# A change to a kernel

A Trainium2 kernel in raw Bass. Each change is traced through the code before it is run; then its result is given, and at the end why.

## The inputs

From the reference program:

~~~python
D_MODEL = 1024
BATCH = 1
SEQ = 512
DEPTH = 2
GRID_W = 64
CTX_LEN = 256
ROPE_BASE = 10000.0
Q_BLOCK = 128
EPS = 1e-6
MLA_HEADS = D_MODEL // 128
MLA_NOPE = 64
MLA_ROPE = 32
MLA_QK = MLA_NOPE + MLA_ROPE
MLA_V = 64
Q_LORA = 3 * D_MODEL // 8
KV_LORA = D_MODEL // 4
MLA_IN = Q_LORA + KV_LORA + MLA_ROPE
CONV_CH = D_MODEL // 2
CONV_K = 31
EVEN_IN = MLA_IN + 2 * CONV_CH
EVEN_OUT = MLA_HEADS * MLA_V + CONV_CH
RW_N = 64
RW_HEADS = D_MODEL // 128
RW_DIM = RW_HEADS * RW_N
DECAY_LORA = 64
ICLR_LORA = 64
GATE_LORA = 128
SHIFT_K = 3
RW_IN = 3 * RW_DIM + 2 * DECAY_LORA + 2 * ICLR_LORA + GATE_LORA
GN_EPS = 64e-5
NA_HEADS = D_MODEL // 128
NA_DIM = 64
WIN_H = 8
WIN_W = 16
NA_IN = 3 * NA_HEADS * NA_DIM
ODD_IN = RW_IN + NA_IN
ODD_OUT = RW_DIM + NA_HEADS * NA_DIM
N_EXPERTS = 16
D_EXPERT = D_MODEL
EC_FACTOR = 2
N_HEADS = 16
HEAD_DIM = D_MODEL // N_HEADS
HD = N_HEADS * HEAD_DIM
ROT_DIM = HEAD_DIM // 4
ROPE_THETA = 500000.0
N_KV_GROUPS = 2
CMP_LEN = 32
def setup_inputs(seed=0):
    out = dict(first_inputs(seed))
    for name, value in second_inputs(seed + 1).items():
        if name != "x":
            out[name + "_2"] = value
    return out
def setup_inputs(seed=0):
    import zlib
    import numpy as np
    out = dict(_drawn_inputs(seed))
    spreads = {}
    factors = {'norm1_g': 3.21,
     'mla_q_norm': 8.0,
     'mla_kv_norm': 7.194,
     'mla_q_g': 8.0,
     'mla_k_g': 8.0,
     'cv_dw_b': 5.405,
     'cv_ln_g': 4.174,
     'cv_ln_b': 8.0,
     'rw_w2': 4.635,
     'rw_k_k': 4.117,
     'rw_k_a': 3.308,
     'rw_r_k': 2.944,
     'rw_gn_g': 5.622,
     'rw_gn_b': 8.0,
     'na_q_g': 8.0,
     'na_k_g': 8.0,
     'na_rpb': 6.93,
     'a_norm_2': 4.938,
     'a_b_f_2': 2.942,
     'a_q_gain_2': 8.0,
     'a_k_gain_2': 7.623,
     'kv_norm_2': 8.0,
     'kc_pe_2': 8.0,
     'vc_pe_2': 63.198,
     'kc_gain_2': 8.0,
     'ks_gain_2': 8.0,
     'kw_gain_2': 8.0,
     'b_norm_2': 8.0,
     'b_b_gate_2': 49.39,
     'b_q_gain_2': 8.0,
     'f_norm_2': 2.744,
     'f_conv_b_2': 5.716}
    for name, (base, spread) in spreads.items():
        noise = np.random.default_rng([zlib.crc32(name.encode()), seed]).standard_normal(out[name].shape)
        drawn = base * np.exp(spread * noise) if base else spread * noise
        out[name] = __import__('jax').numpy.asarray(drawn.astype(out[name].dtype))
    for name, factor in factors.items():
        out[name] = (out[name] * factor).astype(out[name].dtype)
    return out
~~~

## The kernel

This version passes the check below. Parts that the changes do not touch are left out, as marked.

~~~python
from contextlib import ExitStack
import concourse.bass as bass
import numpy as np
from concourse import mybir
F32 = mybir.dt.float32
F32R = mybir.dt.float32r
I32 = mybir.dt.int32
ALU = mybir.AluOpType
ACT = mybir.ActivationFunctionType
AX_X = mybir.AxisListType.X
P = 128
D = 1024
KD = D // P
SEQ = 512
CTX = 256
LT = SEQ // P
CT = CTX // P
NT = LT + CT
TOK = SEQ + CTX
EPS = 1e-6
# ... lines 21 to 24 left out
    turn = 0
    LOW, HALF = 100, 70
    def __init__(self, nc):
        self.nc = nc
    def __enter__(self):
        self.ctx = ExitStack()
# ... lines 31 to 34 left out
    def sb(self, name, shape, dt=F32):
        return self.ctx.enter_context(self.nc.sbuf_tensor(f"{name}_{Stage.turn}", shape, dt))
    def ps(self, name, shape, dt=F32):
        return self.ctx.enter_context(self.nc.psum_tensor(f"{name}_{Stage.turn}", shape, dt))
    def sem(self, name):
        s = self.nc.alloc_semaphore(f"{name}_{Stage.turn}", num=self.next)
        self.next += 1
        self.sems.append(s)
        return s
    def block(self):
        self.ctx.enter_context(ExitStack())
        return self.ctx.enter_context(self.nc.Block(no_gpsimd_drain=True))
# ... lines 47 to 51 left out
    def __init__(self, eng, sem):
        self.eng, self.sem, self.n = eng, sem, 0
# ... lines 54 to 70 left out
def modulation(nc, cT, ada_w, ada_b, modT, gates, mod_dram, ident, first=(), rest=()):
    W, HK, NL, NP = 512, KD // 2, 4, 3
# ... lines 73 to 80 left out
        land = st.sb("ada_landing", [P, NL, HK, W])
        wh, wl = (st.sb(f"ada_{n}", [P, NP, HK, W], F32R) for n in ("hi", "lo"))
        mod = st.sb("mod", [2, 6 * D])
        bias = st.sb("ada_bias", [2, 6 * D])
# ... lines 85 to 185 left out
def norm_turn(nc, x, width, outT, segments, ident, keep=None, lowT=None):
    K = width // P
    tiles = [t for s in segments for t in range(s[0], s[0] + s[1])]
    n = len(tiles)
    t0 = tiles[0]
    with Stage(nc) as st:
        junk = st.sb("squares", [P, width])
        xn = keep if keep is not None else st.sb("normed", [P, n, width])
        ss = st.sb("sum_squares", [P, n])
        rms = st.sb("mean_square", [P, n])
        rt = st.sb("root", [P, n])
        rs = st.sb("inverse_root", [P, n])
        ps = [st.ps(f"turn_ps{i}", [P, 512]) for i in range(4)]
        squared = st.sem("squared")
        mean_ready = st.sem("mean_ready")
        root_ready = st.sem("root_ready")
# ... lines 202 to 212 left out
        def _(act):
            for i, t in enumerate(tiles):
                if i:
                    act.wait_ge(squared, i)
                nc.scalar.activation(junk[:, :], x[:, t, 0:width], ACT.Square, accum_out=ss[:, i:i + 1]) \
                    .then_inc(squared, 1)
            act.wait_ge(mean_ready, 1)
            nc.scalar.activation(rt[:, :], rms[:, :], ACT.Sqrt).then_inc(root_ready, 1)
            if lowT is not None:
                u = 0
                for first, count, gain, shift in segments:
                    for k in range(K):
# ... lines 225 to 228 left out
                        else:
                            ins = nc.scalar.activation(to, src, ACT.Identity, scale=gain[:, k:k + 1],
                                                       bias=shift[:, k:k + 1])
# ... lines 232 to 234 left out
        def _(dve):
            dve.wait_ge(squared, n)
            nc.vector.tensor_scalar(rms[:, :], ss[:, :], 1.0 / width, EPS, ALU.mult, ALU.add).then_inc(mean_ready, 1)
            dve.wait_ge(root_ready, 1)
            nc.vector.reciprocal(rs[:, :], rt[:, :]).then_inc(inv_ready, 1)
# ... lines 240 to 268 left out
        def _(pool):
            for u, (first, count, gain, shift, k) in enumerate(units if shifted else ()):
                pool.wait_ge(kept, u + 1)
                nc.gpsimd.tensor_scalar(lowT[:, k, first * P:(first + count) * P], part[:, u % 4, 0:count * P],
                                        shift[:, k:k + 1], None, ALU.add).then_inc(low_ready, 1)
        @block.tensor
        def _(pe):
            u = 0
            for first, count, gain, shift in segments:
                pe.wait_ge(normed, first - t0 + count)
                for k in range(K):
                    if u >= 4:
                        pe.wait_ge(kept, u - 3)
                    for j in range(count):
                        mm = nc.tensor.transpose(ps[u % 4][:, j * P:(j + 1) * P],
# ... lines 284 to 290 stand in the diff
    pieces = [(job, a, min(a + PW, job[2])) for job in jobs for a in range(0, job[2], PW)]
    whole_tiles = sorted({t for job in jobs for t in job[3]}) if whole is not None else []
    def units(piece):
        job, a, b = piece
        if job[0] == "tok":
            return [(t,) for t in job[3]]
        return [(f, r) for f in range(a // P, b // P) for r in job[3]]
    before = [sum(len(units(p)) for p in pieces[:c]) for c in range(len(pieces) + 1)]
    with Stage(nc) as st:
        land = st.sb("w_landing", [P, RING, K, PW])
        wh, wl = (st.sb(f"w_{n}", [P, RING, K, PW], F32R) for n in ("hi", "lo"))
        ps = [st.ps(f"lin_ps{i}", [P, 512]) for i in range(NB)]
        landed = [st.sem(f"w_landed{i}") for i in range(RING)]
        low_landed = [st.sem(f"low_landed{k}") for k in range(K if low_from is not None else 0)]
        beside_done = st.sem("beside_done")
# ... lines 306 to 314 left out
        def _(sp):
            for c, (job, a, b) in enumerate(pieces):
                if c >= RING:
                    sp.wait_ge(split, c - RING + 1)
                sp.dma_start(land[:, c % RING, :, 0:b - a], wv[:, :, job[1] + a:job[1] + b]).then_inc(landed[c % RING], 16)
        @block.gpsimd
        def _(pool):
            for k in range(len(low_landed)):
                pool.dma_start(hl[:, k, :], low_from[:, k, :]).then_inc(low_landed[k], 16)
            for dst, src in beside:
                pool.dma_start(dst, src).then_inc(beside_done, 16)
            if beside:
                pool.wait_ge(beside_done, 16 * len(beside))
# ... lines 328 to 359 left out
        def _(act):
            def hi_part(c):
                if c < len(pieces):
                    _, a, b = pieces[c]
                    act.wait_ge(landed[c % RING], 16 * (c // RING + 1))
                    if c >= RING:
                        act.wait_ge(summed, before[c - RING + 1])
# ... lines 367 to 375 left out
        def _(dve):
            chain = Chain(dve, chained)
            def lo_part(c):
                if c < len(pieces):
                    _, a, b = pieces[c]
                    dve.wait_ge(hi_ready, c + 1)
                    nc.vector.tensor_tensor(wl[:, c % RING, :, 0:b - a], land[:, c % RING, :, 0:b - a],
                                            wh[:, c % RING, :, 0:b - a].bitcast(F32), ALU.subtract).then_inc(split, 1)
            lo_part(0)
            for i, t in enumerate(whole_tiles):
                cols = slice(t * P, (t + 1) * P)
                dve.wait_ge(rows_hi, i + 1)
                nc.vector.tensor_tensor(hl[:, :, cols], whole[:, :, cols], hh[:, :, cols].bitcast(F32), ALU.subtract) \
                    .then_inc(rows_split, 1)
            for c in range(1, RING):
                lo_part(c)
            u = 0
            for c, piece in enumerate(pieces):
                job, a, b = piece
                for unit in units(piece):
                    dve.wait_ge(summed, u + 1)
                    if job[0] == "tok":
                        ins = job[4](ps[u % NB][:, 0:b - a], chain, *unit, a, b)
                    else:
                        ins = job[4](ps[u % NB][:, 0:unit[1][1] - unit[1][0]], chain, *unit)
# ... lines 401 to 406 stand in the diff
    chunks = [(job, g) for job in jobs for g in range(2)]
    with Stage(nc) as st:
        land = st.sb("w_landing", [P, NL, HK, 512])
        wh, wl = (st.sb(f"w_{n}", [P, NP, HK, 512], F32R) for n in ("hi", "lo"))
        ps = [[st.ps(f"lin_ps{i}_{t}", [P, 512]) for t in range(B)] for i in range(2)]
        landed = [st.sem(f"w_landed{i}") for i in range(NL)]
# ... lines 413 to 419 left out
        rows = [sum(len(j[2]) for j in jobs[:n]) for n in range(len(jobs) + 1)]
        @block.sync
        def _(sp):
            for c, ((c0, width, _, _), g) in enumerate(chunks):
                if c >= NL:
                    sp.wait_ge(split, c - NL + 1)
                sp.dma_start(land[:, c % NL, :, 0:width], wv[g][:, :, c0:c0 + width]).then_inc(landed[c % NL], 16)
        @block.tensor
        def _(pe):
            for c, ((c0, width, tiles, _), g) in enumerate(chunks):
                n = c // 2
                pe.wait_ge(split, c + 1)
                if n >= 2 and g == 0:
                    pe.wait_ge(kept, rows[n - 1])
# ... lines 434 to 444 left out
        def _(act):
            for c, ((c0, width, _, _), g) in enumerate(chunks):
                act.wait_ge(landed[c % NL], 16 * (c // NL + 1))
# ... lines 448 to 452 left out
        def _(dve):
# ... lines 454 to 459 left out
            def keep_rows(n):
                c0, width, tiles, keep = jobs[n]
                for i, t in enumerate(tiles):
                    if i < len(tiles) - 1:
                        dve.wait_ge(summed, rows[n] - n + i + 1)
                    else:
                        dve.wait_ge(used, 2 * n + 2)
                    keep(ps[n % 2][i][:, 0:width], chain, t).then_inc(kept, 1)
# ... lines 468 to 473 left out
def head_norm(nc, z, tiles, heads, dim, gain, pre=None, rope=None, scale=1.0):
    n = len(tiles)
    with Stage(nc) as st:
        sq = st.sb("squares", [P, n, heads, dim])
        ss = st.sb("sum_squares", [P, n, heads])
        rt = st.sb("root", [P, n, heads])
        assembled = st.sem("assembled")
        squared = st.sem("squared")
        mean_ready = st.sem("mean_ready")
        root_ready = st.sem("root_ready")
# ... lines 484 to 495 left out
        def _(act):
            if pre:
                act.wait_ge(assembled, 1)
            for i, t in enumerate(tiles):
                nc.scalar.activation(sq[:, i], z[:, t], ACT.Square).then_inc(squared, 1)
            act.wait_ge(mean_ready, 1)
            nc.scalar.activation(rt[:, :, :], ss[:, :, :], ACT.Sqrt).then_inc(root_ready, 1)
        @block.vector
        def _(dve):
# ... lines 505 to 522 left out
            if rope:
                rtiles, c0, halves, w, cos, sin = rope
                W = halves * 2 * w
# ... lines 526 to 544 left out
def turn(nc, jobs, ident, split=False):
# ... lines 546 to 623 left out
def attention(nc, units, ident, scale, dv=64, beside=()):
# ... lines 625 to 638 left out
        scored = st.sem("scored")
# ... lines 640 to 752 left out
def glu_padded(nc, a, gate, hp, pad):
    with Stage(nc) as st:
# ... lines 755 to 758 left out
        def _(act):
            nc.scalar.activation(gate, gate, ACT.Sigmoid).then_inc(sig, 1)
# ... lines 761 to 768 left out
def depthwise_steps(nc, hp, w, bias, acc):
    CK, CC = w.shape[2], hp.shape[1]
# ... lines 771 to 784 left out
def layer_norm_rows(nc, x, tiles, width):
    n = len(tiles)
    with Stage(nc) as st:
        stats = st.sb("stats", [P, n, 6])
        mv = st.sb("mean_var", [P, n, 2])
        rt = st.sb("root", [P, n])
        var_ready = st.sem("var_ready")
        root_ready = st.sem("root_ready")
# ... lines 793 to 795 left out
        def _(act):
            act.wait_ge(var_ready, 1)
            nc.scalar.activation(rt[:, :], rt[:, :], ACT.Sqrt).then_inc(root_ready, 1)
        @block.vector
        def _(dve):
            chain = Chain(dve, chained)
            for i, t in enumerate(tiles):
                last = nc.vector.bn_stats(stats[:, i, :], x[:, t, 0:width])
            chain(last)
            for i in range(n):
                last = nc.vector.bn_aggr(mv[:, i, :], stats[:, i, :])
            chain(last)
            nc.vector.tensor_scalar(rt[:, :], mv[:, :, 1], EPS, None, ALU.add).then_inc(var_ready, 1)
            dve.wait_ge(root_ready, 1)
# ... lines 810 to 813 left out
def silu_turn(nc, x, tiles, width, outT, gain, bias, ident):
    K = width // P
    groups = [tiles[i:i + 4] for i in range(0, len(tiles), 4)]
    with Stage(nc) as st:
# ... lines 818 to 821 left out
        jobs = [(k, g) for g in groups for k in range(K)]
# ... lines 823 to 831 left out
        def _(act):
            for u, (k, g) in enumerate(jobs):
                act.wait_ge(turned, u + 1)
                nc.scalar.activation(outT[:, k, g[0] * P:(g[-1] + 1) * P], ps[u % 4][:, 0:len(g) * P], ACT.Silu,
                                     bias=bias[:, k:k + 1], scale=gain[:, k:k + 1]).then_inc(kept, 1)
N_EXP = 16
def expert_rows(nt):
    LR = 2 * SEQ // N_EXP
    CR = 2 * CTX // N_EXP if nt > LT else 0
    return LR, CR, [(0, LT, 0, LR)] + ([(LT, CT, LR, LR + CR)] if CR else [])
def modulated_gains(nc, g, modT, part, gm):
    def steps(chain):
# ... lines 844 to 850 stand in the diff
    R = LR + CR
    RT = R if CR else P
    rows_of = [0] * LT + [1] * (nt - LT)
    NROW = 2 if CR else 1
    E = N_EXP
    HK, QK, NL, NP = KD // 2, KD // 4, 4, 3
    order = [(w, 0, q) for w in (w1, w3) for q in range(4)]
    for e in range(1, E):
        order += [(w1, e, q) for q in range(4)] + [(w3, e, q) for q in range(4)] + [(w2, e - 1, q) for q in range(4)]
    order += [(w2, E - 1, q) for q in range(4)]
    G1, GE = 8, 12
# ... lines 862 to 879 stand in the diff
        left = st.sb("left", [E, nt * P])
        topv = st.sb("top_values", [E, R])
        top8 = st.sb("top_index", [E, R], mybir.dt.uint32)
# ... lines 883 to 885 left out
        nT = st.sb("normedT", [P, KD, nt * P])
        with nc.sbuf_tensor(f"normed_rows_{i}", [P, nt, D], F32) as h:
            pass
        wl = [st.sb(f"w_lo{c}", [P, QK, D], F32R) for c in range(NP)]
        p1 = st.ps("gate_ps", [P, D])
        p3 = st.ps("up_ps", [P, D])
        py = st.ps("down_ps", [P, D])
# ... lines 893 to 902 stand in the diff
        a_turned, top_ready, top_turned = st.sem("affinity_turned"), st.sem("top_ready"), st.sem("top_turned")
        idx_ready = st.sem("tokens_ready")
        chained = st.sem("chained")
# ... lines 906 to 924 left out
        def _(sp):
            def load(g):
                w, e, q = order[g]
                if g >= NL:
                    sp.wait_ge(split, g - NL + 1)
# ... lines 930 to 939 stand in the diff
            for t in range(nt):
                sp.wait_ge(h_ready, t + 1)
                sp.dma_start(tile_rows(t, h_dram), h[:, t, :]).then_inc(h_stored, 16)
            for row, (t0, n, r0, r1) in enumerate(seqs):
                sp.dma_start(g2r[r0:r1, :], mod_dram[row, 5 * D:6 * D].partition_broadcast(r1 - r0)) \
                    .then_inc(g2_landed, 16)
            for t in range(nt):
                sp.dma_start(tile_rows(t, sum_dram), x[:, t, :]).then_inc(x_stored, 16)
            for g in range(NL, len(order)):
                load(g)
            sp.wait_ge(y_added, 16 * E)
            for t in range(nt):
                sp.dma_start(x[:, t, :], tile_rows(t, sum_dram)).then_inc(x_back, 16)
            sp.wait_ge(x_back, 16 * nt)
        @block.gpsimd
        def _(pool):
# ... lines 956 to 960 left out
            pool.wait_ge(h_stored, 16 * nt)
            gather(0)
            gather(1)
            pool.wait_ge(x_stored, 16 * nt)
# ... lines 965 to 971 left out
                nc.gpsimd.indirect_dma_start(out=sum_dram,
                                             out_offset=bass.IndirectOffsetOnAxis(ap=idx[:, e:e + 1], axis=0),
                                             in_=ys[e % 2], in_offset=None, compute_op=ALU.add).then_inc(y_added, 16)
# ... lines 975 to 980 stand in the diff
                    pe.wait_ge(n_kept, 2 * (t - 1))
                for k in range(KD):
# ... lines 983 to 995 stand in the diff
            mm.then_inc(a_turned, 1)
            pe.wait_ge(top_ready, 1)
            nc.tensor.transpose(misc[1][0:R, 0:E], topv[:, :], ident[0:E, 0:E])
            nc.tensor.transpose(misc[1][0:R, E:2 * E], topi[:, :], ident[0:E, 0:E]).then_inc(top_turned, 1)
            def turn_rows(e):
                pe.wait_ge(gathered[e % 2], 16 * (e // 2 + 1))
                for half in range(2):
                    for kk in range(HK):
                        k = half * HK + kk
                        mm = nc.tensor.transpose(misc[half][:, kk * R:(kk + 1) * R], rows[e % 2][:, k * P:(k + 1) * P],
                                                 ident[0:R, 0:R])
                    mm.then_inc(rows_turned, 1)
            def quarter(out, v, g):
                pe.wait_ge(split, g + 1)
                q, c = order[g][2], g % NP
                for kk in range(QK):
                    k = q * QK + kk
                    first, last = k == 0, k == KD - 1
                    for n in range(2):
                        cols = slice(n * 512, (n + 1) * 512)
                        nc.tensor.matmul(out[0:R, cols], v[0][:, k, :], wh[c][:, kk, cols], start=first, stop=False,
                                         skip_group_check=True)
                        nc.tensor.matmul(out[0:R, cols], v[0][:, k, :], wl[c][:, kk, cols], start=False, stop=False,
                                         skip_group_check=True)
# ... lines 1020 to 1057 left out
        def _(act):
            def hi_part(g):
                if g >= len(order):
                    return
                act.wait_ge(landed[g % NL], 16 * (g // NL + 1))
                if g >= NP:
                    act.wait_ge(used, g - NP + 1)
                nc.scalar.activation(wh[g % NP][:, :, :], land[g % NL][:, :, :], ACT.Copy).then_inc(hi_ready, 1)
# ... lines 1066 to 1069 left out
                                         ps[half][:, 0:HK * width].rearrange("p (k r) -> p k r", k=HK)[:, :, 0:R],
                                         ACT.Copy).then_inc(done, 1)
            def silu(e):
                act.wait_ge(used, (4 if e == 0 else G1 + (e - 1) * GE + 4))
# ... lines 1074 to 1091 stand in the diff
                hi_part(g)
            turned_hi(misc, R, xs[0], 0, rows_turned, xs_hi)
            for g in range(NP, G1):
                hi_part(g)
# ... lines 1096 to 1113 left out
        def _(dve):
# ... lines 1115 to 1117 left out
            def lo_part(g):
# ... lines 1119 to 1121 left out
                tt(wl[g % NP][:, :, :], land[g % NL][:, :, :], wh[g % NP][:, :, :].bitcast(F32), ALU.subtract) \
# ... lines 1123 to 1129 left out
            def hidden(e, used_up):
                dve.wait_ge(silu_ready, e + 1)
                dve.wait_ge(used, used_up)
                tt(hid[0:R, :], p3[0:R, :], hid[0:R, :], ALU.mult).then_inc(hid_ready, 1)
            def rows_out(e, used_up):
                dve.wait_ge(used, used_up)
                if e >= 2:
# ... lines 1137 to 1154 stand in the diff
            dve.wait_ge(scored, 1)
            chain(nc.vector.tensor_reduce(m[:, :], pl, AX_X, ALU.max))
            tt(ex[:, :, :], pl, m[:, :].unsqueeze(2).broadcast_to(wide), ALU.subtract).then_inc(ready, 1)
            dve.wait_ge(expd, 1)
            chain(nc.vector.tensor_reduce(s[:, :], ex[:, :, :], AX_X, ALU.add))
            chain(nc.vector.reciprocal(s[:, :], s[:, :]))
# ... lines 1161 to 1177 left out
            dve.wait_ge(h_stored, 16 * nt)
# ... lines 1179 to 1188 left out
            for f in range(E - 1):
# ... lines 1190 to 1195 left out
                hidden(f + 1, g0 + 8)
# ... lines 1197 to 1202 left out
                rows_out(f, g0 + GE)
            turned_lo(misc, RT, hT[0], hT[1], E - 1, hid_hi, hid_kept)
            lo_part(G1 + GE * (E - 1) + 3)
# ... lines 1206 to 1212 stand in the diff
        def sb(name, shape, c=ctx):
            return c.enter_context(nc.sbuf_tensor(name, shape, F32))
        with nc.sbuf_tensor("h1T_low_0", [P, KD, TOK], F32R) as hl:
            pass
        catT = sb("mixedT", [P, KD, TOK])
        with ExitStack() as c1:
            gm = sb("gm1_0", [P, 2, KD], c1)
            U = sb("mla_in", [P, NT, QL + KVL + RD], c1)
            modulated_gains(nc, d["norm1_g"][:, 0, :], modT, 1, gm)
            tiles = list(range(NT))
            M = QL + KVL + RD
            with ExitStack() as c2:
                A = sb("conv_a", [P, 4, TOK], c2)
                G = sb("conv_gate", [P, 4, TOK], c2)
                with nc.sbuf_tensor("h1T_0", [P, KD, TOK], F32R) as hT:
# ... lines 1228 to 1234 left out
                           [("tok", 0, M, tiles, keepU),
                            ("feat", M, CONV, [(0, SEQ), (SEQ, TOK)], keepF(A)),
                            ("feat", M + CONV, CONV, [(0, SEQ), (SEQ, TOK)], keepF(G))])
# ... lines 1238 to 1241 left out
            V = sb("kv_0", [P, NT, H8, 128], c1)
            Z = sb("qk_0", [P, NT, H8, DQ], c1)
# ... lines 1244 to 1262 left out
            def assemble(chain):
                last = nc.vector.tensor_copy(Z[:, :, :, 0:64].rearrange("p t h d -> p (t h) d"),
                                             V[:, :, :, 0:64].rearrange("p t h d -> p (t h) d"))
                for t in tiles:
                    last = nc.vector.tensor_copy(Z[:, t, :, 64:DQ], U[:, t, QL + KVL:].unsqueeze(1)
# ... lines 1268 to 1273 left out
            for h in range(H8):
                for t in range(NT):
                    lo, hi = (0, NT) if t < LT else (LT, NT)
# ... lines 1277 to 1280 left out
                    units.append((mms, n, [V[:, j, h, 64:128] for j in range(lo, hi)], O[:, t, h * 64:(h + 1) * 64]))
            acc = U[:, :, :].rearrange("p t m -> p (t m)")[:, 0:4 * TOK].rearrange("p (c t) -> p c t", c=4)
            attention(nc, units, ident, DQ ** -0.5, beside=depthwise_steps(nc, hp, cst["cv_w"], cst["cv_b"], acc))
            cr = vr[:, :, 0:CONV]
            turn(nc, [([acc[:, c, t * P:(t + 1) * P] for c in range(4)], cr[:, t, :], None) for t in tiles], ident)
            layer_norm_rows(nc, cr, tiles, CONV)
# ... lines 1287 to 1294 stand in the diff
            nc.sbuf_tensor(f"mixedT_lo_{Stage.turn}", [P, K, n], F32R) as hl:
        turns = [0]
        def keep(ps, chain, t, a, b):
            to = x[:, t, a:b]
            i = turns[0] % 2
# ... lines 1300 to 1306 stand in the diff
    linear_split(nc, hh, hl, w, [(c, 512, tiles, keep(c)) for c in (0, 512)], RING=2)
def store_rows(nc, x, out, n):
    with Stage(nc) as st:
# ... lines 1310 to 1312 left out
        def _(sp):
            sp.dma_start(out.rearrange("o (t p) d -> p (o t) d", p=P), x[:, 0:n, :]).then_inc(stored, 16)
            sp.wait_ge(stored, 16)
RC = P
NCHUNK = TOK // RC
LEVELS = 7
RW = 512
DECAY = float(np.exp(-0.5))
def wkv_direction(nc, back, LW, CC, AD, U, kk, V, Y, S, em, etm, mid, spare, spare2, cst):
# ... lines 1322 to 1335 left out
    LC = LV - 1
    with Stage(nc) as st:
# ... lines 1338 to 1350 left out
        Z0, MT, QB, QK = ([buf(f"{n}{g}") for g in range(2)] for n in ("XT", "MT", "QBT", "QKT"))
        Z = (Z0, [spared(5 + g) for g in range(2)])
# ... lines 1353 to 1740 left out
        keepm = st.sb("keep", [P, 4 * TOK])
# ... lines 1742 to 1793 left out
def head_unit_keys(nc, U, kk, T, cst):
    with Stage(nc) as st:
# ... lines 1796 to 1801 left out
        root = st.sem("root_ready")
# ... lines 1803 to 1806 left out
        def _(dve):
# ... lines 1808 to 1815 left out
            dve.wait_ge(root, 1)
# ... lines 1817 to 1827 left out
        def _(act):
# ... lines 1829 to 1831 left out
            nc.scalar.activation(inv[:, :, :], inv[:, :, :], ACT.Sqrt).then_inc(root, 1)
GN_EPS = 64e-5
def group_norm_gate(nc, Y, T, d, gn_g, gn_b, catT, ident):
    with Stage(nc) as st:
# ... lines 1836 to 1843 left out
        root = st.sem("root_ready")
# ... lines 1845 to 1849 left out
        def _(sp):
            sp.dma_start(g2[:, :], d["rw_g2"]).then_inc(landed, 16)
        @block.scalar
        def _(act):
            act.wait_ge(var, 1)
            nc.scalar.activation(va[:, :], va[:, :], ACT.Sqrt).then_inc(root, 1)
        @block.vector
        def _(dve):
# ... lines 1858 to 1869 left out
            dve.wait_ge(root, 1)
            chain(nc.vector.reciprocal(va[:, :], va[:, :]))
            chain(tt(y3, y3, va[:, :].unsqueeze(2).broadcast_to(wide), ALU.mult))
            rows = [P, LT, RW]
# ... lines 1874 to 1878 left out
            for k in range(4):
                dve.wait_ge(turned, k + 1)
                nc.vector.tensor_copy(catT[:, k, :], ps[k][:, :])
        @block.tensor
        def _(pe):
# ... lines 1884 to 1887 left out
            pe.wait_ge(done, LT)
            for k in range(4):
                for t in range(LT):
# ... lines 1891 to 1904 stand in the diff
        hh = ctx.enter_context(nc.sbuf_tensor("h1T_hi_1", [P, KD, TOK], F32R))
        low_dram = nc.dram_tensor("h1T_low_1", (P, KD, TOK), F32R).ap()
        x_kept = nc.dram_tensor("x_kept", (P, LT, D), F32).ap()
        modulated_gains(nc, d["norm1_g"][:, 1, :], modT, 1, gm)
        with ExitStack() as c1:
            VN = sb("na_v", [P, NT, NAD], c1)
            Q = x[:, LT:NT, :].rearrange("p t (u v) -> p (t u) v", v=NAD)
            K = catT[:, :, :].rearrange("p k t -> p (k t)")[:, 0:NT * NAD].rearrange("p (t v) -> p t v", v=NAD)
            def keep(buf):
                return lambda ps, chain, t, a, b: nc.vector.tensor_copy(buf[:, t, a:b], ps)
            with nc.sbuf_tensor("h1T_low_1a", [P, KD, TOK], F32R) as hl:
                norm_turn(nc, x, D, hh, [(0, LT, gm[:, 0, :], modT[:, 0, :, 0]), (LT, CT, gm[:, 1, :], modT[:, 0, :, 1])],
                          ident, lowT=hl)
                linear(nc, (hh, hl), KD, d["od_w_in"],
                       [("tok", RWI, 512, tiles[:LT], keep(Q)), ("tok", RWI + 512, 512, tiles, keep(K)),
                        ("tok", RWI + 1024, 512, tiles, keep(VN))],
                       beside=[(low_dram, hl[:, :, :]), (x_kept, x[:, 0:LT, :])])
# ... lines 1922 to 1929 left out
            with ExitStack() as c2:
                bias = sb("na_bias", [P, H8, NDR, 64], c2)
# ... lines 1932 to 1946 left out
        U = sb("rk", [P, 8, TOK])
        T = sb("lora_in", [P, 3, TOK])
        V = sb("v_rows", [P, NT, RW])
        VF = x[:, 0:LT, :].rearrange("p t d -> p (t d)")[:, 0:4 * TOK].rearrange("p (j t) -> p j t", j=4)
        with nc.sbuf_tensor("h1T_low_1b", [P, KD, TOK], F32R) as hl:
# ... lines 1952 to 1965 left out
            linear(nc, (hh, hl), KD, d["od_w_in"],
                   [("feat", 0, 512, rg, shifted(U, 0, 0)), ("feat", 512, 512, rg, shifted(U, 4, 4)),
                    ("feat", 1024, 512, rg, shifted(VF, 0, 8)), ("feat", 1536, 384, rg, shifted(T, 0, 12))], RING=2,
                   low_from=low_dram)
            turn(nc, [([VF[:, j, t * P:(t + 1) * P] for j in range(4)], V[:, t, :], None) for t in tiles], ident)
        kk, LW = hT[:, 0:4, :], hT[:, 4:8, :]
        with ExitStack() as c1:
# ... lines 1973 to 1978 left out
            with ExitStack() as c2:
                CC, AD = (sb(n, [P, 4, TOK], c2) for n in ("log_w_sum", "rate"))
# ... lines 1981 to 1984 left out
                for dr in range(2):
                    vector_steps(nc, lambda chain: nc.vector.memset(S[:, :, :], 0.0))
                    decay_and_rate(nc, dr, T, LW, CC, AD, em, etm, mid, d, cst)
                    wkv_direction(nc, dr == 1, LW, CC, AD, U, kk, V, Y, S[:, :, :], em, etm, mid,
                                  catT[:, 0:4, :], x[:, 0:LT, :], cst)
            gn = sb("gn", [P, 2, RW], c1)
# ... lines 1991 to 1997 stand in the diff
    with Stage(nc) as st:
        fT = st.sb("fT", [H16, SEQ])
        ab = st.sb("abs", [H16, SEQ])
        ex = st.sb("exp", [H16, SEQ])
        ones = st.sb("ones", [H16, SEQ])
# ... lines 2003 to 2017 left out
        def _(act):
            act.wait_ge(absed, 1)
            nc.scalar.activation(ex[:, :], ab[:, :], ACT.Exp, scale=-1.0).then_inc(exped, 1)
            act.wait_ge(exped, 1)
            nc.scalar.activation(ex[:, :], ex[:, :], ACT.Ln, bias=1.0).then_inc(logged, 1)
# ... lines 2023 to 2049 left out
def forgetting(nc, d, x, cst):
    ident = cst["ident"]
    tiles = list(range(LT))
    with ExitStack() as ctx:
        def sb(name, shape, c=ctx):
            return c.enter_context(nc.sbuf_tensor(name, shape, F32))
        def sbr(name, shape, c=ctx):
            return c.enter_context(nc.sbuf_tensor(name, shape, F32R))
        hs = sbr("haT", [P, 2, KD, SEQ])
        hh, hl = hs[:, 0], hs[:, 1]
        qs = hs[:, :, :, :].rearrange("p a k t -> p (a k) t")
        V, Q = (sb(n, [P, LT, D]) for n in ("fa_v", "fa_q"))
        c1 = ctx.enter_context(ExitStack())
        K = sb("fa_k", [P, LT, D], c1)
# ... lines 2064 to 2067 left out
        def keep(buf, c, w=512):
            return lambda ps, chain, t: nc.vector.tensor_copy(buf[:, t, c:c + w], ps)
        jobs = [(i * D + c, 512, tiles, keep(b, c)) for i, b in enumerate((Q, K, V)) for c in (0, 512)]
# ... lines 2071 to 2079 left out
        for buf, gain, scale in ((Q, "a_q_gain", 0.125), (K, "a_k_gain", 1.0)):
            head_norm(nc, buf[:, :, :].rearrange("p t (h d) -> p t h d", h=H16), tiles, H16, 64, cst[gain],
                      scale=scale)
# ... lines 2083 to 2094 left out
def conv_ffn(nc, d, layer, x, cst):
    ident = cst["ident"]
    fw, fb = cst["f_conv_w"][:, layer], cst["f_conv_b"][:, layer]
    NL, NP, UP = 4, 3, 2 * F_TILES
# ... lines 2099 to 2101 left out
        hh, hl = (ctx.enter_context(nc.sbuf_tensor(f"ffn_inT_{n}{layer}", [P, KD, SEQ], F32R)) for n in ("hi", "lo"))
        norm_turn(nc, x, D, hh, [(0, LT, cst["f_norm"][:, layer, :], None)], ident, lowT=hl)
        st = ctx.enter_context(Stage(nc))
        gh, gl = (st.sb(f"hidden_{n}", [P, F_TILES, SEQ], F32R) for n in ("hi", "lo"))
        land = st.sb("w_chunks", [P, NL, D])
# ... lines 2107 to 2117 left out
        hid = st.sem("hidden_ready")
# ... lines 2119 to 2259 left out
        hid = st.sb("cmp_hidden", [P, 2, 2, 2, 32])
# ... lines 2261 to 2338 left out
        scored = st.sem("scored")
# ... lines 2340 to 2412 left out
def sparse_attention(nc, d, x, cst):
    ident = cst["ident"]
    tiles = list(range(LT))
    with ExitStack() as ctx:
        def sb(name, shape, c=ctx):
            return c.enter_context(nc.sbuf_tensor(name, shape, F32))
# ... lines 2419 to 2429 left out
        def keep(buf, c=0, w=P):
# ... lines 2431 to 2471 left out
        hh, hl = hs[:, 0], hs[:, 1]
        qs = hs[:, :, :, :].rearrange("p a k t -> p (a k) t")
        norm_turn(nc, x, D, hh, [(0, LT, cst["b_norm"], None)], ident, lowT=hl)
        Q = sb("nb_q", [P, LT, D])
        linear_split(nc, hh, hl, d["b_w_in"], [(c, 512, tiles, keep(Q, c, 512)) for c in (0, 512)] +
                     [(D, 48, tiles, keep(gt, 0, 48))])
        head_norm(nc, Q[:, :, :].rearrange("p t (h d) -> p t h d", h=H16), tiles, H16, 64, cst["b_q_gain"],
                  scale=0.125, rope=(tiles, 0, 1, 8, cos[:, :, :], sin[:, :, :]))
# ... lines 2480 to 2517 left out
def build(nc, d, out, until=99, start=0):
    with ExitStack() as ctx:
        def sb(name, shape, dt=F32):
            return ctx.enter_context(nc.sbuf_tensor(name, shape, dt))
# ... lines 2522 to 2524 left out
        cst = {n: sb(n, list(d[n].shape)) for n in names}
# ... lines 2526 to 2528 left out
        loads = [(x[:, 0:LT, :], d["x"].rearrange("(t p) d -> p t d", p=P)),
                 (x[:, LT:NT, :], d["ctx"].rearrange("(t p) d -> p t d", p=P))]
        loads += [(cst[n][...], d[n]) for n in names if n not in ("conds", "ident")]
        loads += [(cst[n][...], d[n].partition_broadcast(P)) for n in wide]
        needed = [(cst[n][...], d[n]) for n in ("conds", "ident")]
        cst = {n: a[...] for n, a in cst.items()}
        d = dict(d) | {"norm1_g": cst["norm1_g"]}
        for i in range(2):
            with ExitStack() as c0:
                modT = c0.enter_context(nc.sbuf_tensor(f"modT{i}", [P, 2, KD, 2], F32))
                gates = c0.enter_context(nc.sbuf_tensor(f"gates{i}", [P, 2 - i, D], F32))
                mod_dram = nc.dram_tensor(f"mod_rows_{i}", (2, 6 * D), F32).ap()
# ... lines 2541 to 2555 stand in the diff
            conv_ffn(nc, d, 0, x, cst)
        if until >= 7 and start < 7:
            sparse_attention(nc, d, x, cst)
# ... lines 2559 to 2561 left out
def host_inputs(a):
# ... lines 2563 to 2565 left out
    o["x"], o["ctx"] = a["x"][0], a["ctx"][0]
# ... lines 2567 to 2596 left out
    before = (i[:, None] < i[None, :]).astype(np.float32)
# ... lines 2598 to 2637 left out
    Stage.turn = 0
# ... lines 2639 to 2644 left out
~~~

## The check

Each version is built for the chip and then run in the instruction-level simulator with its race detector on. The run must end, and the outputs must be finite and agree with the reference within bounds. A version can fail by a data race, a semaphore race, a deadlock, NaN or inf, wrong values, a read of memory that it has not written, or a refusal by the build. The simulator fills memory that was never written with NaN and refuses most reads of bytes that still belong to an earlier tile.

## Change 1, to the kernel above

~~~diff
--- before.py
+++ after.py
@@ -284,7 +284,7 @@
                                                  xn[:, first - t0 + j, k * P:(k + 1) * P], ident)
                     mm.then_inc(turned, 1)
                     u += 1
-def linear(nc, h, K, w, jobs, RING=3, whole=None, low_from=None, beside=()):
+def linear(nc, h, K, w, jobs, RING=3, whole=None, low_from=None, beside=(), then=None):
     hh, hl = h
     PW, NB = 256, 8
     wv = w.rearrange("(k p) n -> p k n", p=P)
@@ -401,6 +401,9 @@
                     ins.then_inc(kept, 1)
                     u += 1
                 lo_part(c + RING)
+                if c == 1 and then is not None:
+                    dve.wait_ge(beside_done, 16 * len(beside))
+                    then()
 def linear_split(nc, hh, hl, w, jobs, RING=3):
     HK, NL, NP, B = KD // 2, RING, RING, 4
     wv = w.rearrange("(g k p) n -> g p k n", p=P, k=HK)
@@ -844,7 +847,21 @@
         for row in range(2):
             nc.vector.tensor_tensor(gm[:, row, :], g, modT[:, part, :, row], ALU.mult)
     vector_steps(nc, steps)
-def mixture(nc, d, i, x, nt, mod_dram, cst):
+class RowGains:
+    def __init__(self, nc, ctx, d, i, rows, mod_dram):
+        self.nc, self.rows = nc, rows
+        self.shared = ctx.enter_context(nc.sbuf_tensor(f"gains_then_rows_{Stage.turn}", [P, 4, D], F32))
+        self.hid = ctx.enter_context(nc.sbuf_tensor(f"gain_then_hidden_{Stage.turn}", [P, D], F32))
+        self.gain, self.shift = self.shared[:, 0:2, :], self.shared[:, 2:4, :]
+        self.loads = [(self.hid[:, :], d["norm2_g"][i].partition_broadcast(P))]
+        for r in range(rows):
+            self.loads.append((self.gain[:, r, :], mod_dram[r, 4 * D:5 * D].partition_broadcast(P)))
+            self.loads.append((self.shift[:, r, :], mod_dram[r, 3 * D:4 * D].partition_broadcast(P)))
+    def combine(self):
+        for r in range(self.rows):
+            self.nc.vector.scalar_tensor_tensor(out=self.gain[:, r, :], in0=self.gain[:, r, :], scalar=1.0,
+                                                in1=self.hid[:, :], op0=ALU.add, op1=ALU.mult)
+def mixture(nc, d, i, x, nt, mod_dram, cst, gains):
     ident = cst["ident"]
     w1, w3, w2 = d["moe_w1"][i], d["moe_w3"][i], d["moe_w2"][i]
     LR, CR, seqs = expert_rows(nt)
@@ -862,18 +879,18 @@
     h_dram = nc.dram_tensor(f"normed_dram_{i}", (nt * P, D), F32).ap()
     sum_dram = nc.dram_tensor(f"summed_dram_{i}", (nt * P, D), F32).ap()
     with Stage(nc) as st:
-        land = [st.sb(f"w_quarter{c}", [P, QK, D]) for c in range(NL)]
+        land = [st.sb(f"w_quarter{c}", [P, QK, D]) for c in range(nt // 2)]
+        st.sb("gains_of_the_stage_before", [P, 5, D])
+        land += [st.sb(f"w_quarter{c}", [P, QK, D]) for c in range(nt // 2, NL)]
         wh = [st.sb(f"w_hi{c}", [P, QK, D], F32R) for c in range(NP)]
         xs = [st.sb(f"rowsT{c}", [P, KD, R], F32R) for c in range(2)]
         hT = [st.sb(f"hiddenT{c}", [P, KD, R], F32R) for c in range(2)]
-        hid = st.sb("hidden", [P, D])
+        hid, shared, gain, shift = gains.hid, gains.shared, gains.gain, gains.shift
         g2r = st.sb("row_gain", [R, D])
-        shared = st.sb("gains_then_rows", [P, 4, D])
-        gain, shift = shared[:, 0:2, :], shared[:, 2:4, :]
         rows, ys = [shared[0:R, c, :] for c in range(2)], [shared[0:R, 2 + c, :] for c in range(2)]
-        ng = hid
         rw = st.sb("router", [P, KD, E])
         ss, rs = (st.sb(n, [P, nt]) for n in ("sum_squares", "inverse_root"))
+        eps = st.sb("eps", [P, 1])
         junk = st.sb("squares", [P, D])
         ex = st.sb("affinity", [P, nt, E])
         m, s = st.sb("row_max", [P, nt]), st.sb("row_sum", [P, nt])
@@ -893,10 +910,10 @@
         misc = [st.ps(f"misc_ps{c}", [P, 512]) for c in range(2)]
         pl = misc[0][:, 0:nt * E].rearrange("p (t e) -> p t e", e=E)
         landed = [st.sem(f"quarter_landed{c}") for c in range(NL)]
-        consts = st.sem("gains_landed")
         router_landed = st.sem("router_landed")
         g2_landed = st.sem("row_gain_landed")
-        squared, mean_ready, root_ready = st.sem("squared"), st.sem("mean_ready"), st.sem("root_ready")
+        squared, root_ready = st.sem("squared"), st.sem("root_ready")
+        eps_ready = st.sem("eps_ready")
         h_ready, h_stored, x_stored = st.sem("h_ready"), st.sem("h_stored"), st.sem("x_stored")
         n_turned, n_kept, scored = st.sem("normed_turned"), st.sem("normed_kept"), st.sem("scored")
         ready, expd, soft = st.sem("logits_ready"), st.sem("exp_ready"), st.sem("softmax_ready")
@@ -930,10 +947,6 @@
                 src = w[e, q * QK * P:(q + 1) * QK * P, :]
                 sp.dma_start(land[g % NL][:, :, :], src.rearrange("(k p) n -> p k n", p=P)) \
                     .then_inc(landed[g % NL], 16)
-            sp.dma_start(ng[:, :], d["norm2_g"][i].partition_broadcast(P)).then_inc(consts, 16)
-            for r in range(NROW):
-                sp.dma_start(gain[:, r, :], mod_dram[r, 4 * D:5 * D].partition_broadcast(P)).then_inc(consts, 16)
-                sp.dma_start(shift[:, r, :], mod_dram[r, 3 * D:4 * D].partition_broadcast(P)).then_inc(consts, 16)
             sp.dma_start(rw[:, :, :], d["moe_router"][i].rearrange("(k p) e -> p k e", p=P)).then_inc(router_landed, 16)
             for g in range(NL):
                 load(g)
@@ -975,6 +988,14 @@
         @block.tensor
         def _(pe):
             bank = (p3, py)
+            def logits(t):
+                if t == 0:
+                    pe.wait_ge(router_landed, 16)
+                pe.wait_ge(n_kept, 2 * t + 2)
+                for k in range(KD):
+                    mm = nc.tensor.matmul(pl[:, t, :], nT[:, k, t * P:(t + 1) * P], rw[:, k, :],
+                                          start=(k == 0), stop=(k == KD - 1), skip_group_check=True)
+                return mm
             for t in range(nt):
                 pe.wait_ge(h_ready, t + 1)
                 if t >= 2:
@@ -983,13 +1004,9 @@
                     mm = nc.tensor.transpose(bank[t % 2][:, k * P:(k + 1) * P], h[:, t, k * P:(k + 1) * P], ident)
                     if k % HK == HK - 1:
                         mm.then_inc(n_turned, 1)
-            pe.wait_ge(router_landed, 16)
-            for t in range(nt):
-                pe.wait_ge(n_kept, 2 * t + 2)
-                for k in range(KD):
-                    mm = nc.tensor.matmul(pl[:, t, :], nT[:, k, t * P:(t + 1) * P], rw[:, k, :],
-                                          start=(k == 0), stop=(k == KD - 1), skip_group_check=True)
-            mm.then_inc(scored, 1)
+                if t:
+                    logits(t - 1)
+            logits(nt - 1).then_inc(scored, 1)
             pe.wait_ge(soft, 1)
             for t in range(nt):
                 mm = nc.tensor.transpose(p1[0:E, t * P:(t + 1) * P], ex[:, t, :], ident)
@@ -1074,18 +1091,24 @@
                 if e:
                     act.wait_ge(hid_turned, 2 * e)
                 nc.scalar.activation(hid[0:R, :], p1[0:R, :], ACT.Silu).then_inc(silu_ready, 1)
-            for t in range(nt):
+            def root(t):
                 if t:
                     act.wait_ge(squared, t)
                 nc.scalar.activation(junk[:, :], x[:, t, :], ACT.Square, accum_out=ss[:, t:t + 1]).then_inc(squared, 1)
-            act.wait_ge(mean_ready, 1)
-            nc.scalar.activation(rs[:, :], ss[:, :], ACT.Sqrt).then_inc(root_ready, 1)
+                act.wait_ge(squared, t + 1)
+                nc.scalar.activation(rs[:, t:t + 1], ss[:, t:t + 1], ACT.Sqrt, bias=eps[:, :], scale=1.0 / D) \
+                    .then_inc(root_ready, 1)
+            act.wait_ge(eps_ready, 1)
+            for t in range(min(3, nt)):
+                root(t)
             for t in range(nt):
                 for half in range(2):
                     act.wait_ge(n_turned, 2 * t + half + 1)
                     nc.scalar.activation(nT[:, half * HK:(half + 1) * HK, t * P:(t + 1) * P],
                                          (p3, py)[t % 2][:, half * 512:(half + 1) * 512]
                                          .rearrange("p (k r) -> p k r", k=HK), ACT.Copy).then_inc(n_kept, 1)
+                if t + 3 < nt:
+                    root(t + 3)
             act.wait_ge(ready, 1)
             nc.scalar.activation(ex[:, :, :], ex[:, :, :], ACT.Exp).then_inc(expd, 1)
             for g in range(NP):
@@ -1137,18 +1160,12 @@
                     dve.wait_ge(y_added, 16 * (e - 1))
                 nc.vector.scalar_tensor_tensor(out=ys[e % 2], in0=py[0:R, :], scalar=gall[:, e:e + 1],
                                                in1=g2r[0:R, :], op0=ALU.mult, op1=ALU.mult).then_inc(y_ready, 1)
-            dve.wait_ge(consts, 16 * (1 + 2 * NROW))
-            for r in range(NROW):
-                last = nc.vector.scalar_tensor_tensor(out=gain[:, r, :], in0=gain[:, r, :], scalar=1.0, in1=ng[:, :],
-                                                      op0=ALU.add, op1=ALU.mult)
-            chain(last)
+            nc.vector.memset(eps[:, :], EPS).then_inc(eps_ready, 1)
             if RT > R:
                 nc.vector.memset(hid[R:RT, :], 0.0)
-            dve.wait_ge(squared, nt)
-            nc.vector.tensor_scalar(ss[:, :], ss[:, :], 1.0 / D, EPS, ALU.mult, ALU.add).then_inc(mean_ready, 1)
-            dve.wait_ge(root_ready, 1)
-            chain(nc.vector.reciprocal(rs[:, :], rs[:, :]))
             for t in range(nt):
+                dve.wait_ge(root_ready, t + 1)
+                chain(nc.vector.reciprocal(rs[:, t:t + 1], rs[:, t:t + 1]))
                 chain(nc.vector.scalar_tensor_tensor(out=h[:, t, :], in0=x[:, t, :], scalar=rs[:, t:t + 1],
                                                      in1=gain[:, rows_of[t], :], op0=ALU.mult, op1=ALU.mult))
                 tt(h[:, t, :], h[:, t, :], shift[:, rows_of[t], :], ALU.add).then_inc(h_ready, 1)
@@ -1206,7 +1223,7 @@
             rows_out(E - 1, G1 + GE * (E - 1) + 4)
 QL, KVL, RD, DQ = 384, 256, 32, 96
 CONV = 512
-def even_layer(nc, d, x, modT, gates, cst, rows):
+def even_layer(nc, d, x, modT, gates, cst, mod_dram):
     ident = cst["ident"]
     seg = lambda g: [(0, LT, g, None), (LT, CT, g, None)]
     with ExitStack() as ctx:
@@ -1287,8 +1304,11 @@
             silu_turn(nc, cr, tiles, CONV, catT[:, 4:8, :], cst["cv_g"], cst["cv_lb"], ident)
             turn(nc, [([O[:, t, k * P:(k + 1) * P] for t in ts], catT[:, k, ts[0] * P:(ts[-1] + 1) * P], None)
                       for ts in (range(LT), range(LT, NT)) for k in range(4)], ident)
-        add_gated(nc, catT, KD, d["ev_w_out"], x, list(range(NT)), lambda t: gates[:, 0 if t < LT else 1, :])
-def add_gated(nc, inT, K, w, x, tiles, gate):
+        gains = RowGains(nc, ctx, d, 0, 2, mod_dram)
+        add_gated(nc, catT, KD, d["ev_w_out"], x, list(range(NT)), lambda t: gates[:, 0 if t < LT else 1, :], gains.loads,
+                  gains.combine)
+        return gains
+def add_gated(nc, inT, K, w, x, tiles, gate, beside, then):
     n = inT.shape[2]
     with nc.sbuf_tensor(f"gated_{Stage.turn}", [P, 2, 256], F32) as tmp, \
             nc.sbuf_tensor(f"mixedT_hi_{Stage.turn}", [P, K, n], F32R) as hh, \
@@ -1300,7 +1320,7 @@
             turns[0] += 1
             chain(nc.vector.tensor_tensor(tmp[:, i, 0:b - a], ps, gate(t)[:, a:b], ALU.mult))
             return nc.vector.tensor_tensor(to, to, tmp[:, i, 0:b - a], ALU.add)
-        linear(nc, (hh, hl), K, w, [("tok", 0, D, tiles, keep)], RING=3 if n == TOK else 2, whole=inT)
+        linear(nc, (hh, hl), K, w, [("tok", 0, D, tiles, keep)], whole=inT, beside=beside, then=then)
 def add_split(nc, hh, hl, w, x, tiles):
     def keep(c):
         return lambda ps, chain, t: nc.vector.tensor_tensor(x[:, t, c:c + 512], x[:, t, c:c + 512], ps, ALU.add)
@@ -1891,14 +1911,14 @@
                     mm = nc.tensor.transpose(ps[k][:, t * P:(t + 1) * P], Y[:, t, k * P:(k + 1) * P], ident)
                 mm.then_inc(turned, 1)
 NDR = 14
-def odd_layer(nc, d, x, modT, gates, cst):
+def odd_layer(nc, d, x, modT, gates, cst, mod_dram):
     ident = cst["ident"]
     RWI, NAD = 1920, 512
     tiles = list(range(NT))
-    with ExitStack() as ctx:
+    with ExitStack() as outer, ExitStack() as ctx:
         def sb(name, shape, c=ctx):
             return c.enter_context(nc.sbuf_tensor(name, shape, F32))
-        catT = sb("mixedT_1", [P, KD, SEQ])
+        catT = sb("mixedT_1", [P, KD, SEQ], outer)
         gm = sb("gm1_1", [P, 2, KD])
         with nc.sbuf_tensor("h1T_1", [P, KD, TOK], F32) as hT:
             pass
@@ -1991,7 +2011,10 @@
             load_all(nc, [(gn[:, 0, :], d["gn_g"].partition_broadcast(P)), (gn[:, 1, :], d["gn_b"].partition_broadcast(P)),
                           (x[:, 0:LT, :], x_kept)])
             group_norm_gate(nc, Y, T, d, gn[:, 0, :], gn[:, 1, :], catT, ident)
-        add_gated(nc, catT, KD, d["od_w_out"], x, tiles[:LT], lambda t: gates[:, 0, :])
+        ctx.close()
+        gains = RowGains(nc, outer, d, 1, 1, mod_dram)
+        add_gated(nc, catT, KD, d["od_w_out"], x, tiles[:LT], lambda t: gates[:, 0, :], gains.loads, gains.combine)
+        return gains
 F_TILES = 2816 // P
 NCMP = (SEQ - 32) // 16 + 1
 def forget_sums(nc, F, b_f, negs, ident):
@@ -2541,15 +2564,15 @@
                 if i == 0 and start < 2:
                     modulation(nc, cst["conds"], d["ada_w"][0], d["ada_b"][0], modT, gates, mod_dram, cst["ident"],
                                needed, loads)
-                    even_layer(nc, d, x, modT, gates, cst, None)
+                    gains = even_layer(nc, d, x, modT, gates, cst, mod_dram)
                     if until >= 2:
-                        mixture(nc, d, 0, x, NT, mod_dram, cst)
+                        mixture(nc, d, 0, x, NT, mod_dram, cst, gains)
                 if i == 1 and start < 4 and until >= 3:
                     modulation(nc, cst["conds"], d["ada_w"][1], d["ada_b"][1], modT, gates, mod_dram, cst["ident"])
                     if start < 3:
-                        odd_layer(nc, d, x, modT, gates, cst)
+                        gains = odd_layer(nc, d, x, modT, gates, cst, mod_dram)
                     if until >= 4:
-                        mixture(nc, d, 1, x, LT, mod_dram, cst)
+                        mixture(nc, d, 1, x, LT, mod_dram, cst, gains)
         if until >= 5 and start < 5:
             forgetting(nc, d, x, cst)
         if until >= 6 and start < 6:
~~~

### Trace

1. Hunks in order.
   - `linear`: new argument `then`; at `c == 1` DVE waits on `beside_done` and calls it.
   - `RowGains`: `shared` [P,4,D] (16 KiB per partition), `hid` [P,D] (4 KiB), a load list and `combine`.
   - `mixture` buffers: `nt // 2` quarters, a 5·D placeholder, then the other quarters; `hid`, `shared`, `gain`, `shift` come from `gains`; `eps` is added.
   - `mixture` semaphores: `consts` and `mean_ready` go, `eps_ready` comes. Sync loses the gain loads.
   - PE: logits are interleaved one tile behind the transposes.
   - ACT: Square and Sqrt per tile through `root(t)`. DVE: eps memset, reciprocal per tile.
   - `even_layer`, `odd_layer`, `add_gated`, `build`: gains are created, passed and returned; RING is always 3; `ctx.close()` comes early in the odd layer.

2. `linear`. With D = 1024 and PW = 256 there are 4 pieces, so `c == 1` occurs once. Could DVE wait for ever? Pool issues every `beside` DMA with no earlier wait, since `low_landed` is empty here. The even list has 1 + 2·2 = 5 loads and target 80; the odd list has 3 and target 48. Both waits use the full total, the point at which the Trainium skill's DMA page says all data has landed. No partial value is used. At c = 1, `lo_part(4)` returns at its bound check. The wait closes.

3. `combine` on DVE: `gain[r] = (gain[r] + 1) * hid`, inputs and output fp32 in SBUF, all starting at partition 0, scalar immediate. It is legal, and the two rows are disjoint. Nothing later in `linear` reads `gain`. There is no increment on it; the next reader is DVE in `mixture`, in a later block. `modulated_gains` likewise ends on an instruction without an increment inside `vector_steps`, but that helper's body is left out. The block is built with `no_gpsimd_drain=True`, which excepts gpsimd only, and Pool waits for its own DMAs explicitly. Also, at least 2 pieces of `keep` instructions with `chain` and semaphore waits follow `combine` on DVE (c = 2, 3; 12 units in the even layer and 8 in the odd). The order holds on what is printed.

4. Sources of the loads. `mod_dram` is written in `modulation`, stages before; `mixture` read the same rows before. `norm2_g[i]` is an input. Source columns: gain takes [4D,5D), shift [3D,4D), as in the removed lines. Pool DMAs carry no cast and no transpose. This closes.

5. Lifetime: `gains` tensors belong to `ctx` (even) or `outer` (odd), which close on return, before `mixture` reads them. Do other tensors take those bytes?
   - Even: `sb` is defined, `h1T_low_0` opens and closes, then `catT` is the first tensor that stays: 8·768·4 = 24576 bytes. `c1` is closed when `RowGains` is made, so `shared` starts at base + 24576 and `hid` ends at base + 45056.
   - `mixture` with nt = 6: three quarters of 2·1024·4 = 8192 give 24576; the placeholder takes 5·1024·4 = 20480, up to 45056. Exact cover.
   - Odd: `catT` is 8·512·4 = 16384 in `outer`; `ctx.close()` frees the rest. nt = 4 gives two quarters, 16384, then the placeholder. Exact cover.
   The base is the same, since `modT` and `gates` stay open. Lines 31 to 34 of `Stage.__enter__` are left out. The kernel's idiom `as h: pass` already uses a closed tensor's bytes beneath later ones, so addresses act as a stack. The bytes are read under the names that wrote them.

6. In the odd layer `outer` holds `catT`, then `ctx` is closed, then gains go into `outer`: last in, first out is kept. The second close at the end of the `with` finds an empty stack. `add_gated` reads `catT`, still open. Closes.

7. Space. Even `add_gated`, KiB: x 24, gates 8, modT 0.125, catT 24, gains 20, tmp 2, hh 24, hl 24, rings 3·24 = 72; total about 198.1, with the constants `cst` on top. About 208 are usable by the Trainium skill's SBUF page. The sizes of `cst` are left out, so the total cannot be formed; about 9.8 KiB remain for it. The visible ones are small: `ident` 0.5, `cv_w` about 0.5, gain rows of a few hundred bytes. This remains an open risk. Odd, with RING 3: 24 + 4 + 16 + 20 + 2 + 32 + 72 = 170. Fine.

8. `eps`: memset on DVE, `eps_ready` to 1; ACT waits for 1 before the first Sqrt. Sqrt(ss/1024 + eps) is the old mean plus EPS. `bias=eps[:, :]` is [P,1], legal on ACT. In `root(t)`, Square increments `squared` to t+1 and ACT waits t+1 before Sqrt reads `ss[:, t]`, so the accumulator read is ordered. `junk` is rewritten only after the previous Square. Closes.

9. Deadlock among ACT, DVE and PE, nt = 6? ACT runs root 0..2, so `root_ready` = 3. DVE makes h 0..2. PE: t = 0 transposes into p3, `n_turned` 2. PE t = 1: py, `n_turned` 4; then `logits(0)` waits `n_kept` 2. ACT copies tile 0 (needs `n_turned` 1, 2), `n_kept` 2, then root(3). PE t = 2 waits `h_ready` 3 and `n_kept` 2; then `logits(1)` waits `n_kept` 4, given after ACT tile 1, whose `n_turned` 4 is already in. ACT tile 2 needs `n_turned` 6, which PE t = 2 gives before its `logits(1)`; then root(5). PE t = 5 waits `h_ready` 6, root(5), satisfied, and `n_kept` 8. The last `logits(5)` waits 12. No cycle. With nt = 4, root(3) follows tile 0; the same holds.

10. PSUM: `pl` lies in `misc[0]`; transposes go to p3 and py, other banks. Each `logits(t)` finishes its 8-step group before the next `start`, so the bank-wide clearing of bits in the Trainium skill's PSUM page hits no open group; finished columns keep their data. DVE reads `pl` only after `scored`, on the last matmul. ACT copies p3 halves only after the matching `n_turned`. Router weights are waited for at t = 0, ahead of every logits matmul. Closes.

11. DVE loop: waits `root_ready` t+1, chained reciprocal of column t, chained multiply, then the shift add. ACT writes only columns of `rs` not yet released. The removed `chain(last)` ordered `gain`; step 3 replaces it. `rows_of` gives 0 or 1, and both rows are combined in the even case; only 0 in the odd.

12. Reuse of `shared`: `gather(0)` and `gather(1)` write `rows` after `h_stored` ≥ 16·nt, which follows all `h_ready`, hence every read of gain and shift. `ys` comes later. The memset `hid[64:128]` in the odd case follows `combine`'s read by a stage; silu writes partitions 0..63. No read remains of `ng`, `consts` or `mean_ready` in the printed lines of `mixture`.

13. Weighing: no fault is found. The riskiest access is DVE's read of `gain` after its owner has closed, covered by `st.sb("gains_of_the_stage_before", [P, 5, D])` at the exact offset. The remaining doubt is the space in the even `add_gated`. The forecast is a pass.

Verdict before the run: it passes the check (chance of passing: 82 in 100).

### Result

The version passed the check. It also gave the right result on a Trainium2 chip.

## Why change 1 passed

A near version read memory that it had not written, or went out of bounds:

~~~text
RuntimeError: Attempt to read data for sbuf tensor gains_then_rows_18 (id: 110) accessed memory that's potentially conflicting with
  - h1T_1 (line 1923, 
~~~

From that version to this one:

~~~diff
--- before.py
+++ after.py
@@ -2571,5 +2571,5 @@
                     modulation(nc, cst["conds"], d["ada_w"][1], d["ada_b"][1], modT, gates, mod_dram, cst["ident"])
                     if start < 3:
-                        odd_layer(nc, d, x, modT, gates, cst, mod_dram)
+                        gains = odd_layer(nc, d, x, modT, gates, cst, mod_dram)
                     if until >= 4:
                         mixture(nc, d, 1, x, LT, mod_dram, cst, gains)
~~~

The weak place is which `RowGains` object the second `mixture` receives. `build` calls `mixture(nc, d, 1, x, LT, mod_dram, cst, gains)`, and the name `gains` is already bound from layer 0. Here `gains = odd_layer(nc, d, x, modT, gates, cst, mod_dram)` rebinds it, so layer 1 reads the tensors that its own `gains.loads` and `combine` filled.

The near version differs only in that line: it calls `odd_layer` and drops the result. Python raises no error, and `mixture` takes layer 0's object. The message names a read of `gains_then_rows_18` in conflict with `h1T_1`, a tensor declared in `odd_layer`. The reading instruction is not named; likely it is the DVE multiply by `gain[:, rows_of[t], :]`. Layer 0's bytes had been handed on since, and nothing loaded layer 1's rows under that name.

Within one layer the bytes survive their owner's close because the placeholder covers them: 24576 + 20480 in layer 0 (three quarters of 8192 match `catT`), 16384 + 20480 in layer 1 (two quarters). The deciding rule, that most reads of bytes last written by another tensor are refused, is read from the message and the stated check. Merely declaring another tensor over them is not refused: the placeholder lies over the same bytes, is never written in the printed lines, and this version passes.

The trace in hindsight. The forecast was right. Step 5 decided it, with the exact cover in both layers; its sums recount correctly, though the equal base rests on the left-out `Stage.__enter__`.



The reasons are incomplete. Step 1 notes that gains are "created, passed and returned", and step 5 says the bytes are "read under the names that wrote them", but no step tests the rebinding of `gains` in `build`, which the near version breaks.

The result settles step 7's doubt: the even `add_gated`, 198.125 KiB before `cst`, fits. Its sizes for `cst` were a guess. Step 3 left the `vector_steps` body unseen; the simulated run met no race after `combine`.

To carry over. When a stage starts returning an object that holds its tensors, check that every call site binds the result, above all where the same name already holds an earlier layer's object whose bytes have been reused.
